# Feed-forward phase: SBUF pool order and placement, a separate pool for one W2 block, later loading of the LayerNorm-2 vectors

A Trainium2 kernel in Tile, reviewed for correctness before it was run.

## The reference

~~~python
import math
import jax
import jax.numpy as jnp
from jax import lax
import numpy as np
D_MODEL = 1024
BATCH = 1
SEQ = 1024
DEPTH = 1
DEC_BATCH = 1
DEC_SEQ = 1024
PAST_LEN = 128
HEAD_DIM = 64
A_GROUPS = ((128, 1), (512, 4), (2048, 16))
A_HEADS_PER_GROUP = 4
A_HEADS = A_HEADS_PER_GROUP * len(A_GROUPS)
A_WIDTH = A_HEADS * HEAD_DIM
A_OUT = A_HEADS_PER_GROUP * HEAD_DIM
A_QBLOCK = 64
B_HEADS = 8
B_WIDTH = B_HEADS * HEAD_DIM
GRID_W = 64
NA_ROWS = 8
NA_COLS = 16
NA_QROWS = 8
NA_QCOLS = 16
ROPE_THETA = 500000.0
ROPE_DIMS = HEAD_DIM // 4
D_FF = 4 * D_MODEL
IN_COLS = 3 * A_WIDTH + 3 * B_WIDTH + 2 * D_MODEL
LN_EPS = 1e-5
DEEPNORM_ALPHA = (2.0 * DEPTH) ** 0.25
DEEPNORM_BETA = (8.0 * DEPTH) ** -0.25
NEG_INF = -1e30
kernel_name = "hybrid_dilated_neighbourhood_encoder"
def layer_norm(x, g, b):
    xf = x.astype(jnp.float32)
    mu = jnp.mean(xf, axis=-1, keepdims=True)
    var = jnp.mean(jnp.square(xf - mu), axis=-1, keepdims=True)
    y = (xf - mu) * lax.rsqrt(var + LN_EPS) * g.astype(jnp.float32) + b.astype(jnp.float32)
    return y.astype(x.dtype)
def partial_rope(x):
    s = x.shape[1]
    half = ROPE_DIMS // 2
    inv = ROPE_THETA ** (-jnp.arange(half, dtype=jnp.float32) / half)
    ang = jnp.arange(s, dtype=jnp.float32)[:, None] * inv[None, :]
    cos = jnp.cos(ang)[None, :, None, :]
    sin = jnp.sin(ang)[None, :, None, :]
    xr = x[..., :ROPE_DIMS].astype(jnp.float32)
    x1, x2 = xr[..., :half], xr[..., half:]
    rot = jnp.concatenate([x1 * cos - x2 * sin, x1 * sin + x2 * cos], axis=-1).astype(x.dtype)
    return jnp.concatenate([rot, x[..., ROPE_DIMS:]], axis=-1)
def dilated_window_attention(q, k, v, window, dilation):
    b, s, h, dh = q.shape
    p = window // (2 * dilation)
    l = s // dilation
    qb = math.gcd(A_QBLOCK, l)
    nb = l // qb
    span = qb + 2 * p
    def to_sub(t):
        return t.reshape(b, l, dilation, h, dh).transpose(0, 2, 1, 3, 4)
    qs = to_sub(q).reshape(b, dilation, nb, qb, h, dh)
    pad = ((0, 0), (0, 0), (p, p), (0, 0), (0, 0))
    ks = jnp.pad(to_sub(k), pad)
    vs = jnp.pad(to_sub(v), pad)
    idx = jnp.arange(nb)[:, None] * qb + jnp.arange(span)[None, :]
    kb = jnp.take(ks, idx, axis=2)
    vb = jnp.take(vs, idx, axis=2)
    scores = jnp.einsum('brnqhd,brnkhd->brnhqk', qs, kb,
                        preferred_element_type=jnp.float32) * (dh ** -0.5)
    off = jnp.arange(span)[None, :] - p - jnp.arange(qb)[:, None]
    key_pos = idx - p
    in_seq = (key_pos >= 0) & (key_pos < l)
    valid = (jnp.abs(off) <= p)[None, :, :] & in_seq[:, None, :]
    scores = jnp.where(valid[None, None, :, None, :, :], scores, NEG_INF)
    m = jnp.max(scores, axis=-1, keepdims=True)
    e = jnp.exp(scores - m)
    den = jnp.sum(e, axis=-1, keepdims=True)
    o = jnp.einsum('brnhqk,brnkhd->brnqhd', e / den, vb.astype(jnp.float32))
    lse = (m + jnp.log(den))[..., 0]
    o = o.reshape(b, dilation, l, h, dh).transpose(0, 2, 1, 3, 4).reshape(b, s, h, dh)
    lse = lse.transpose(0, 1, 2, 4, 3).reshape(b, dilation, l, h).transpose(0, 2, 1, 3).reshape(b, s, h)
    return o, lse
def mixer_a(qa, ka, va):
    qa = partial_rope(qa)
    ka = partial_rope(ka)
    outs, lses = [], []
    for g, (window, dilation) in enumerate(A_GROUPS):
        sl = slice(g * A_HEADS_PER_GROUP, (g + 1) * A_HEADS_PER_GROUP)
        o, lse = dilated_window_attention(qa[:, :, sl], ka[:, :, sl], va[:, :, sl], window, dilation)
        outs.append(o)
        lses.append(lse)
    o = jnp.stack(outs, axis=0)
    w = jax.nn.softmax(jnp.stack(lses, axis=0), axis=0)
    return jnp.sum(w[..., None] * o, axis=0)
def neighbourhood_attention(q, k, v, rpb):
    b, s, h, dh = q.shape
    rows = s // GRID_W
    kh, kw = min(NA_ROWS, rows), NA_COLS
    qr, qc = math.gcd(NA_QROWS, rows), NA_QCOLS
    ksr, ksc = min(qr + kh - 1, rows), min(qc + kw - 1, GRID_W)
    nrb, ncb = rows // qr, GRID_W // qc
    r_idx = jnp.arange(rows)
    c_idx = jnp.arange(GRID_W)
    win_r = jnp.clip(r_idx - kh // 2, 0, rows - kh)
    win_c = jnp.clip(c_idx - kw // 2, 0, GRID_W - kw)
    key_r = jnp.minimum(win_r[::qr], rows - ksr)[:, None] + jnp.arange(ksr)[None, :]
    key_c = jnp.minimum(win_c[::qc], GRID_W - ksc)[:, None] + jnp.arange(ksc)[None, :]
    def gather_kv(t):
        t = t.reshape(b, rows, GRID_W, h, dh)
        t = jnp.take(jnp.take(t, key_r, axis=1), key_c, axis=3)
        return t.transpose(0, 1, 3, 2, 4, 5, 6).reshape(b, nrb, ncb, ksr * ksc, h, dh)
    kg = gather_kv(k)
    vg = gather_kv(v)
    qg = q.reshape(b, nrb, qr, ncb, qc, h, dh).transpose(0, 1, 3, 2, 4, 5, 6).reshape(b, nrb, ncb, qr * qc, h, dh)
    q_r = r_idx.reshape(nrb, qr)
    q_c = c_idx.reshape(ncb, qc)
    wr = win_r.reshape(nrb, qr)[:, :, None]
    wc = win_c.reshape(ncb, qc)[:, :, None]
    kr = key_r[:, None, :]
    kc = key_c[:, None, :]
    ok_r = (kr >= wr) & (kr < wr + kh)
    ok_c = (kc >= wc) & (kc < wc + kw)
    dr = jnp.clip(kr - q_r[:, :, None] + NA_ROWS - 1, 0, 2 * NA_ROWS - 2)
    dc = jnp.clip(kc - q_c[:, :, None] + NA_COLS - 1, 0, 2 * NA_COLS - 2)
    bias = rpb.astype(jnp.float32)[:, dr[:, :, :, None, None, None], dc[None, None, None, :, :, :]]
    ok = ok_r[:, :, :, None, None, None] & ok_c[None, None, None, :, :, :]
    bias = jnp.where(ok[None], bias, NEG_INF)
    bias = bias.transpose(1, 4, 0, 2, 5, 3, 6).reshape(nrb, ncb, h, qr * qc, ksr * ksc)
    scores = jnp.einsum('bnmqhd,bnmkhd->bnmhqk', qg, kg,
                        preferred_element_type=jnp.float32) * (dh ** -0.5) + bias[None]
    probs = jax.nn.softmax(scores, axis=-1)
    o = jnp.einsum('bnmhqk,bnmkhd->bnmqhd', probs, vg.astype(jnp.float32))
    o = o.reshape(b, nrb, ncb, qr, qc, h, dh).transpose(0, 1, 3, 2, 4, 5, 6)
    return o.reshape(b, s, h * dh)
def encoder_layer(x, w_in, b_gate, w_branch_a, w_branch_b, w_out, rpb,
                  ln1_g, ln1_b, w_ff1, b_ff1, w_ff2, b_ff2, ln2_g, ln2_b):
    bsz, seq, _ = x.shape
    proj = jnp.einsum('bsd,df->bsf', x, w_in)
    a, c = A_WIDTH, B_WIDTH
    cuts = [a, 2 * a, 3 * a, 3 * a + c, 3 * a + 2 * c, 3 * a + 3 * c, 3 * a + 3 * c + D_MODEL]
    qa, ka, va, qb, kb, vb, ga, gb = jnp.split(proj, cuts, axis=-1)
    ya = mixer_a(qa.reshape(bsz, seq, A_HEADS, HEAD_DIM),
                 ka.reshape(bsz, seq, A_HEADS, HEAD_DIM),
                 va.reshape(bsz, seq, A_HEADS, HEAD_DIM))
    ya = ya.reshape(bsz, seq, A_OUT).astype(x.dtype) @ w_branch_a
    yb = neighbourhood_attention(qb.reshape(bsz, seq, B_HEADS, HEAD_DIM),
                                 kb.reshape(bsz, seq, B_HEADS, HEAD_DIM),
                                 vb.reshape(bsz, seq, B_HEADS, HEAD_DIM), rpb)
    yb = yb.astype(x.dtype) @ w_branch_b
    merged = jax.nn.sigmoid(ga + b_gate[0]) * ya + jax.nn.sigmoid(gb + b_gate[1]) * yb
    x = layer_norm(DEEPNORM_ALPHA * x + merged @ w_out, ln1_g, ln1_b)
    hid = jnp.square(jax.nn.relu(x @ w_ff1 + b_ff1))
    x = layer_norm(DEEPNORM_ALPHA * x + hid @ w_ff2 + b_ff2, ln2_g, ln2_b)
    return x
def setup_inputs(seed: int = 0) -> dict:
    key = jax.random.key(seed)
    ks = jax.random.split(key, 16)
    def nrm(k, shape, scale):
        return jax.random.normal(k, shape, jnp.float32) * scale
    return {
        'x_prompt': nrm(ks[0], (BATCH, SEQ, D_MODEL), 1.0),
        'x_sample': nrm(ks[1], (DEC_BATCH, DEC_SEQ, D_MODEL), 1.0),
        'w_in': nrm(ks[2], (DEPTH, D_MODEL, IN_COLS), D_MODEL ** -0.5),
        'b_gate': nrm(ks[3], (DEPTH, 2, D_MODEL), 0.1),
        'w_branch_a': nrm(ks[4], (DEPTH, A_OUT, D_MODEL), A_OUT ** -0.5),
        'w_branch_b': nrm(ks[5], (DEPTH, B_WIDTH, D_MODEL), B_WIDTH ** -0.5),
        'w_out': nrm(ks[6], (DEPTH, D_MODEL, D_MODEL), DEEPNORM_BETA * D_MODEL ** -0.5),
        'rel_pos_bias': nrm(ks[7], (DEPTH, B_HEADS, 2 * NA_ROWS - 1, 2 * NA_COLS - 1), 0.1),
        'ln1_g': 1.0 + nrm(ks[8], (DEPTH, D_MODEL), 0.02),
        'ln1_b': nrm(ks[9], (DEPTH, D_MODEL), 0.02),
        'w_ff1': nrm(ks[10], (DEPTH, D_MODEL, D_FF), D_MODEL ** -0.5),
        'b_ff1': nrm(ks[11], (DEPTH, D_FF), 0.02),
        'w_ff2': nrm(ks[12], (DEPTH, D_FF, D_MODEL), DEEPNORM_BETA * D_FF ** -0.5),
        'b_ff2': nrm(ks[13], (DEPTH, D_MODEL), 0.02),
        'ln2_g': 1.0 + nrm(ks[14], (DEPTH, D_MODEL), 0.02),
        'ln2_b': nrm(ks[15], (DEPTH, D_MODEL), 0.02),
    }
def reference(x_prompt, x_sample, w_in, b_gate, w_branch_a, w_branch_b, w_out, rel_pos_bias,
              ln1_g, ln1_b, w_ff1, b_ff1, w_ff2, b_ff2, ln2_g, ln2_b):
    y_prompt = x_prompt
    y_sample = x_sample
    for layer in range(DEPTH):
        p = (w_in[layer], b_gate[layer], w_branch_a[layer], w_branch_b[layer], w_out[layer],
             rel_pos_bias[layer], ln1_g[layer], ln1_b[layer], w_ff1[layer], b_ff1[layer],
             w_ff2[layer], b_ff2[layer], ln2_g[layer], ln2_b[layer])
        y_prompt = encoder_layer(y_prompt, *p)
        y_sample = encoder_layer(y_sample, *p)
    return (y_prompt, y_sample)
_drawn_inputs = setup_inputs
def setup_inputs(seed=0):
    import zlib
    import numpy as np
    out = dict(_drawn_inputs(seed))
    spreads = {}
    factors = {'b_gate': 25.655,
     'rel_pos_bias': 8.0,
     'ln1_g': 7.681,
     'ln1_b': 7.326,
     'b_ff1': 19.572,
     'b_ff2': 120.487,
     'ln2_g': 24.19,
     'ln2_b': 23.892}
    for name, (base, spread) in spreads.items():
        noise = np.random.default_rng([zlib.crc32(name.encode()), seed]).standard_normal(out[name].shape)
        drawn = base * np.exp(spread * noise) if base else spread * noise
        out[name] = jnp.asarray(drawn.astype(out[name].dtype))
    for name, factor in factors.items():
        out[name] = (out[name] * factor).astype(out[name].dtype)
    return out
~~~

## The kernel before

This version passed the check below.

Parts that the change does not touch are left out, as marked.

~~~python
from contextlib import ExitStack
import numpy as np
import concourse.bass as bass
import concourse.tile as tile
from concourse import mybir
from concourse._compat import with_exitstack
F32 = mybir.dt.float32
F32R = mybir.dt.float32r
AF = mybir.ActivationFunctionType
ALU = mybir.AluOpType
PSUM = bass.MemoryType.PSUM
DRAM = bass.MemoryType.DRAM
PSB = (2, 3, 1)
TC_KW = {"schedule_with_timeline_sim": True}
P = 128
T = 1024
D = 1024
KT = D // P
FF = 4096
ALPHA = 2.0 ** 0.25
EPS = 1e-5
NEG = -1e30
VA, VB, QA, KA, QB, KB, GA, GB = 1536, 3328, 0, 768, 2304, 2816, 3840, 4864
DIL = (1, 4, 16)
CB_TYPE = (0, 1, 1, 2)
CB_C0 = (0, 8, 24, 40)
TYPE_W = (24, 32, 24)
TYPE_DC = (23, 15, 15)
NROW = 12
MOFF = (0, 288, 672, 960, 1248, 1632)
PR, PC = 23, 47
# ... lines 32 to 68 left out
def encoder_kernel(ctx, tc, xs, w_in, b_gate, w_a, w_b, w_out, rpb, ln1_g, ln1_b, w1, b1, w2, b2,
                   ln2_g, ln2_b, ident_d, rope_d, maska_d, maskb_d, outs):
    nc = tc.nc
    def pool(name, bufs=1, side=None, space=None):
        kw = {} if space is None else {"space": space}
        if space is not DRAM:
            kw["reuse_waits"] = "tile"
        if side is not None:
            kw["side"] = side
        return tc.alloc_tile_pool(name=name, bufs=bufs, **kw)
    def f(ap):
        return ap.bitcast(F32)
    def rev(v, dim):
        step, n = v.ap[dim]
        return bass.AP(tensor=v.tensor, offset=v.offset + step * (n - 1),
                       ap=[[-step, n] if i == dim else list(d) for i, d in enumerate(v.ap)])
    def sub(eng, out, a, b):
        eng.tensor_tensor(out, a, b, op=ALU.subtract)
# ... lines 87 to 90 left out
    const = ctx.enter_context(tc.tile_pool(name="const", bufs=1))
    ident = const.tile([P, P], F32, name="ident")
    nc.sync.dma_start(ident, ident_d)
    bg = const.tile([P, 2, KT], F32, name="bg")
    gb1 = const.tile([P, 2, KT], F32, name="gb1")
    b1t = const.tile([P, FF // P], F32, name="b1t")
    mhalf = const.tile([P, 1], F32, name="mhalf")
    nc.gpsimd.memset(mhalf, -0.5)
    lnc = const.tile([P, 3], F32, name="lnc")
    for i, v in enumerate((-1.0 / 32, EPS, 32.0)):
        nc.gpsimd.memset(lnc[:, i:i + 1], v)
    dram = ctx.enter_context(tc.tile_pool(name="dram", bufs=1, space=DRAM))
    vd = [dram.tile([10, 1152, 256], F32, name=f"vd{b}") for b in range(len(xs))]
    abd = [dram.tile([6, P, T], F32, name=f"abd{b}") for b in range(len(xs))]
    std = [dram.tile([2, 3, 32, P], F32, name=f"std{b}") for b in range(len(xs))]
    wd = [dram.tile([2, 3, 2, T], F32, name=f"wd{b}") for b in range(len(xs))]
    gd = [dram.tile([2, KT, P, T], F32, name=f"gd{b}") for b in range(len(xs))]
    hidd = [dram.tile([FF // 256, 7, P, 512], F32, name=f"hidd{b}") for b in range(len(xs))]
    resd = [dram.tile([8, P, D], F32, name=f"resd{b}") for b in range(len(xs))]
    agd = dram.tile([2, D], F32, name="agd")
    rawd = [dram.tile([4, P, 2, 4, P], F32, name=f"rawd{b}") for b in range(len(xs))]
    prd = dram.tile([8, PR, PC], F32, name="prd")
    ud = [dram.tile([16, 8 * PR, TYPE_W[ty]], F32, name=f"ud{ty}") for ty in range(3)]
    bmd = [dram.tile([8, 2, P, NROW * TYPE_W[ty]], F32, name=f"bmd{ty}") for ty in range(3)]
    def bias_tables():
        bp = pool("biasprep", side="right")
        rp = bp.tile([8, PR, PC], F32, name="rp")
        nc.gpsimd.memset(rp, 0.0)
        rq = bp.tile([8, 15, 31], F32, name="rq")
# ... lines 120 to 128 left out
    def mask_tables():
        mbp = pool("maskb", side="right")
        maskb = mbp.tile([P, 1920], F32, name="maskb")
        nc.sync.dma_start(maskb, maskb_d)
        btp = pool("btm", 6, side="right")
        for ty in range(3):
# ... lines 135 to 137 left out
            for h in range(8):
                for rh in range(2):
                    t = btp.tile([P, 384], F32, name="bt", tag="bt")
# ... lines 141 to 147 left out
    big = ctx.enter_context(tc.tile_pool(name="big", bufs=1, reuse_waits="tile"))
    sm = ctx.enter_context(tc.tile_pool(name="small", bufs=8, reuse_waits="tile"))
    def bigT():
        return [(big.tile([P, KT, 512], F32R, name=f"bh{h}", tag=f"bh{h}"),
                 big.tile([P, KT, 512], F32R, name=f"bl{h}", tag=f"bl{h}")) for h in range(2)]
    def wunit(parts):
        hi = wup.tile([P, KT, P], F32R, name="whi", tag="whi")
        lo = wup.tile([P, KT, P], F32R, name="wlo", tag="wlo")
        k0 = 0
        for src in parts:
            for j in range(0, src.shape[0] // P, 4):
                k = min(4, src.shape[0] // P - j)
                raw = wrw.tile([P, 4, P], F32, name="wraw", tag="wraw")
# ... lines 161 to 170 left out
    def transposes(src, pst, dh, dl, c0):
        for q in range(2):
            pt = pst.tile([P, 4, P], F32, name="pt", tag="pt")
# ... lines 174 to 178 left out
    def layer_norm(z, g, bb, last=0, lnt=None):
        g, bb = (t.rearrange("p (j c) -> p j c", j=2) for t in (g, bb))
        mv = sm.tile([P, 2], F32, name="mv", tag="mv")
        if last:
            junk = lnt.tile([P, 2, 512], F32, name="junk", tag="x")
            ss = sm.tile([P, 6], F32, name="ss", tag="ss")
# ... lines 185 to 195 left out
        st = sm.tile([P, 2, 6], F32, name="bst", tag="bst")
# ... lines 197 to 199 left out
        rs = sm.tile([P, 1], F32, name="rs", tag="rs")
        nc.vector.tensor_scalar(rs, mv[:, 1:2], EPS, None, op0=ALU.add)
        rs2 = sm.tile([P, 1], F32, name="rs2", tag="rs2")
# ... lines 203 to 205 left out
    def normalise(z):
        mv = sm.tile([P, 2], F32, name="mv", tag="mv")
        st = sm.tile([P, 2, 6], F32, name="bst", tag="bst")
# ... lines 209 to 211 left out
        rs = sm.tile([P, 1], F32, name="rs", tag="rs")
        nc.vector.tensor_scalar(rs, mv[:, 1:2], EPS, None, op0=ALU.add)
        rs2 = sm.tile([P, 1], F32, name="rs2", tag="rs2")
        nc.gpsimd.tensor_tensor(rs2, rs, mhalf, op=ALU.pow)
        nb = sm.tile([P, 1], F32, name="nb", tag="nb")
        nc.vector.tensor_scalar(nb, mv[:, 0:1], rs2[:, 0:1], -1.0, op0=ALU.mult, op1=ALU.mult)
        nc.scalar.activation(z, z, AF.Identity, bias=nb, scale=rs2)
    def bcast(pl, vec, name):
        t = pl.tile([P, D], F32, name=name)
# ... lines 221 to 223 left out
    for b, x in enumerate(xs):
# ... lines 225 to 235 left out
        wv = [[vp.tile([P, KT, 512], F32R, name=f"wv{i % 2}{s}", tag=f"wv{i % 2}{s}") for s in range(2)] for i in (1, 0)][::-1]
        def load_v(i):
            col, npair, p0 = groups[i]
            n = npair * P
            if i == 2:
                wv.append([vp.tile([P, KT, 512], F32R, name=f"wv0{s}", tag=f"wv0{s}") for s in range(2)])
            for k in range(KT):
                raw = vrp.tile([P, 512], F32, name="wvr", tag="wvr")
# ... lines 244 to 247 left out
        for i in range(8):
            xt = xp.tile([P, D], F32, name="xt", tag="x")
# ... lines 250 to 253 left out
        if b > 0:
            for t in range(4):
                finish(1, t)
            lnp.release()
            accp.release()
        if b == 0:
            with tc.issue_after(ins.ins):
# ... lines 261 to 264 left out
                agb = const.tile([P, 3, KT], F32, name="agb")
# ... lines 266 to 271 left out
        vz = vtp.tile([64, 256], F32, name="vz", tag="vt")
# ... lines 273 to 276 left out
        for gi, (col, npair, p0) in enumerate(groups):
# ... lines 278 to 284 left out
            for i in range(8):
                ps = psv.tile([P, 512], F32, name="psv", tag="psv")
# ... lines 287 to 290 left out
                vt = vtp.tile([P, 8, 2, 64], F32R, name="vt", tag="vt")
# ... lines 292 to 303 left out
        rope = rop.tile([P, 2, T], F32, name="rope")
        maska = rop.tile([P, 512], F32, name="maska")
# ... lines 306 to 311 left out
        kz = [kzp.tile([P, T], F32R, name=f"kz{s}") for s in range(2)]
# ... lines 313 to 327 left out
        def head_unit(S, n, mask, stc, norm, e0, e1):
            pr = smp.tile([P, 384], F32, name="smk", tag="smk")
# ... lines 330 to 332 left out
            nm = sm.tile([P, 1], F32, name="nm", tag="nm")
# ... lines 334 to 339 left out
            if norm:
                rd = sm.tile([P, 1], F32, name="rd", tag="rd")
# ... lines 342 to 344 left out
        def qk_tiles():
            q2 = [qk.tile([P, T], F32R, name=f"qs{s}", tag=f"qs{s}") for s in range(2)]
            k2 = [qk.tile([P, T], F32R, name=f"kk{s}", tag=f"kk{s}") for s in range(2)]
            return q2, k2, kz
        def split_qk(kind, dst, src):
            for hd in range(2):
                d0, d1 = (slice(0, 64), slice(64, 128)) if hd == 0 else (slice(64, 128), slice(0, 64))
                hi = dst[hd][d0]
                lo = dst[hd][d1] if kind == 0 else dst[2 + hd][d0]
                nc.scalar.copy(hi, src[d0])
                sub(nc.gpsimd if kind == 0 else nc.vector, lo, src[d0], f(hi))
                if kind == 1:
                    nc.vector.tensor_copy(dst[hd][d1], f(hi))
        gate_units = [(s, nt) for nt in range(KT) for s in range(2)]
        def gates(n):
            for _ in range(n):
# ... lines 361 to 363 left out
                gt = xp.tile([P, T], F32, name="gt", tag="x")
                for h in range(2):
                    ps = pmm.tile([P, 512], F32, name="pmm", tag="pmm")
# ... lines 367 to 369 left out
        for jj in range(2):
            og = [ogp.tile([P, T], F32, name=f"og{g}", tag=f"og{g}") for g in range(3)]
            for g in range(3):
# ... lines 373 to 375 left out
                for kind, col, scale in ((0, QA, 0.125), (1, KA, 1.0)):
                    c0 = col + pair * P
                    wu = wunit([w_in[:, c0:c0 + P]])
                    for h in range(2):
                        ps = pmm.tile([P, 512], F32, name="pmm", tag="pmm")
                        mmT(ps, wu, *xT[h])
                        r0 = rp_.tile([P, 512], F32, name="r0", tag="r0")
                        r1 = ap.tile([P, 512], F32, name="r1", tag="r1")
# ... lines 384 to 392 left out
                        r0v = r0.rearrange("p (j r) -> p j r", r=dil)
                        split_qk(kind, [perm(t) for t in (qs if kind == 0 else kk + kl)], r0v)
                gates(1)
                stat = pp.tile([P, 32], F32, name="stat", tag="stat")
                vts = {}
                def vchunk(c):
                    q4 = c // 4
                    if q4 not in vts:
                        vt = vch.tile([P, 4, 256], F32R, name="vt", tag="vt")
# ... lines 402 to 405 left out
                        elif g == 1:
                            v = src[64:64 + T, :].rearrange("(a p r) f -> p r a f", a=2, r=4)
                            for r in range(2):
                                nc.sync.dma_start(f(vt[:, 2 * r:2 * r + 2]), v[:, 2 * q4 + r])
                        else:
                            v = src[64:64 + T, :].rearrange("(i u r) f -> r i u f", u=8, r=2)
                            for r in range(2):
# ... lines 413 to 415 left out
                for u in range(8):
# ... lines 417 to 419 left out
                    elif g == 1:
                        ks, n, ch = 256 * (u // 2), 256, (2 * (u // 2), 2 * (u // 2) + 1)
                        mk = maska[:, 0:256] if u % 2 else maska[:, 128:384]
                    else:
                        ks, n, ch = P * u, P, (u,)
                        mk = maska[:, 384:512]
                    nch = len(ch)
                    e0, e1 = 64 if g == 0 and u == 0 else 0, 192 if g == 0 and u == 7 else n
                    S = pss.tile([P, 2, 256], F32, name="S", tag="S")
                    pt = pspt.tile([P, 4, P], F32, name="pt", tag="pt")
# ... lines 430 to 438 left out
                    if uu == 0:
                        po = pspo.tile([P, 2, 2, P], F32, name="po", tag="po")
                        pth = pp.tile([P, 2, 4, P], F32R, name="pth", tag="pth")
                        ptl = pp.tile([P, 2, 4, P], F32R, name="ptl", tag="ptl")
                    ptv = pt[:, :2 * nch].rearrange("p (h j) q -> p h j q", h=2)
                    if g == 1:
                        ph, pl = (t.rearrange("p h (j u) q -> p h j u q", j=2)[:, :, :, uu] for t in (pth, ptl))
                    else:
                        ph, pl = (t[:, :, nch * uu:nch * uu + nch] for t in (pth, ptl))
                    nc.scalar.copy(ph, ptv)
# ... lines 449 to 453 left out
                    elif g == 1:
                        work = ((u - 1, 0, 0, 2), (u, 2, 0, 2))
                    else:
                        work = ((u - 1, 0, 0, 1), (u, 1, 1, 1))
                    for hd in range(2):
# ... lines 459 to 466 left out
                    if g < 2:
                        tmp = tp.tile([64, 2, 2, P], F32, name="tmp", tag="tmp")
                        nc.scalar.copy(tmp, po[64:128])
                    for hd in range(2):
# ... lines 471 to 474 left out
                        elif g == 1:
                            dst = o.rearrange("p (j r) -> p r j", r=4)[:, u // 2]
                            view = lambda t: t.rearrange("p u q -> p (u q)")
                        else:
                            dst = o.rearrange("p (i r) -> p r i", r=16)[:, 2 * (u - 1):2 * (u + 1)]
                            view = lambda t: t.rearrange("p u (r i) -> p (u r) i", r=2)
                        if g < 2:
                            nc.vector.tensor_tensor(dst, view(po[0:64, hd]), view(tmp[:, hd]), op=ALU.add)
                        elif hd == 0:
                            nc.scalar.copy(dst, view(po[0:64, hd]))
                        else:
                            nc.vector.tensor_copy(dst, view(po[0:64, hd]))
                pst = pspt.tile([32, P], F32, name="pst", tag="pt")
                nc.tensor.transpose(pst, stat, ident)
                stt = pp.tile([32, P], F32, name="stt", tag="stt")
# ... lines 490 to 492 left out
            for st in range(2):
                sg = smp.tile([16, 3, P], F32, name="sg", tag="smk")
# ... lines 495 to 501 left out
                na = smp.tile([16, 3, P], F32, name="na", tag="smk")
# ... lines 503 to 507 left out
            mb = smp.tile([16, P], F32, name="mb", tag="smk")
# ... lines 509 to 520 left out
            for g in range(3):
                wt = xp.tile([P, T], F32, name="wt", tag="x")
# ... lines 523 to 535 left out
        for hp in range(4):
            qs, kk, kl = qk_tiles()
            for kind, col in ((0, QB), (1, KB)):
                c0 = col + hp * P
                wu = wunit([w_in[:, c0:c0 + P]])
                for h in range(2):
                    ps = pmm.tile([P, 512], F32, name="pmm", tag="pmm")
                    mmT(ps, wu, *xT[h])
                    hs = slice(512 * h, 512 * (h + 1))
                    if kind == 0:
                        r0 = rp_.tile([P, 512], F32, name="r0", tag="r0")
                        nc.scalar.activation(r0, ps, AF.Copy, scale=0.125)
                        split_qk(0, [t[:, hs].rearrange("p (c r q) -> p c r q", c=4, r=8) for t in qs],
                                 rev(r0.rearrange("p (r c q) -> p c r q", r=8, c=4), 2))
                    else:
                        split_qk(1, [t[:, hs] for t in kk + kl], ps)
            gates(1)
            kv = [t.rearrange("p (r c) -> p r c", c=64) for t in kk + kl]
            ob = obp.tile([P, T], F32, name="ob", tag="ob")
            bt = {}
            for c2 in range(2):
                vts = []
                for cb in (2 * c2, 2 * c2 + 1):
                    w, c0 = TYPE_W[CB_TYPE[cb]], CB_C0[cb]
                    vt = vch.tile([P, 4, 256], F32R, name="vt", tag="vt")
# ... lines 561 to 564 left out
                for hd in range(2):
                    d0 = slice(64 * hd, 64 * hd + 64)
                    po = pspo.tile([P, 2, 2, P], F32, name="po", tag="po")
                    for ci in range(2):
# ... lines 569 to 572 left out
                        pth = pp.tile([P, 4, 2, P], F32R, name="pth", tag="pth")
                        ptl = pp.tile([P, 4, 2, P], F32R, name="ptl", tag="ptl")
                        for rh in range(2):
                            if (ty, hd, rh) not in bt:
                                t = btp.tile([P, 384], F32, name="bt", tag="bt")
                                nc.sync.dma_start(t[:, :n], bmd[ty][2 * hp + hd, rh])
                                bt[ty, hd, rh] = t
                            S = pss.tile([P, 384], F32, name="S", tag="S")
# ... lines 581 to 585 left out
                            st2 = sm.tile([P, 2], F32, name="st2", tag="st2")
                            pr = head_unit(S, n, bt[ty, hd, rh], (st2[:, 0:1], st2[:, 1:2]), True, 0, n)
                            pt = pspt.tile([P, 3, P], F32, name="pt", tag="pt")
# ... lines 589 to 595 left out
                    tmp = tp.tile([64, 2, 2, P], F32, name="tmp", tag="tmp")
# ... lines 597 to 616 left out
        abt = [abp.tile([P, 6, T], F32R, name=f"ab{s}") for s in range(2)]
# ... lines 618 to 620 left out
        for kt in range(6):
            for h in range(2):
                hs = slice(512 * h, 512 * (h + 1))
                raw = wrw.tile([P, 512], F32, name="abraw", tag="wraw")
# ... lines 625 to 628 left out
        for nt in range(KT):
            ns = slice(nt * P, (nt + 1) * P)
            wu = wunit([w_a[:, ns], w_b[:, ns]])
            sg = [sgp.tile([P, T], F32, name=f"sg{s}", tag=f"sg{s}") for s in range(2)]
# ... lines 633 to 635 left out
            for h in range(2):
                hs = slice(512 * h, 512 * (h + 1))
                py = [pga.tile([P, 512], F32, name=f"py{s}", tag=f"py{s}") for s in range(2)]
# ... lines 639 to 648 left out
        wup.release()
        awp = pool("w1top", 2, side="right")
        opp = pool("w1op", 3, side="right")
        opq = pool("w1oq", 1, side="right")
        zp = pool("z", 4, side="right")
        ttp = pool("tt", 2, side="right")
        z0p = pool("z0", 4, side="right")
        pst = pool("ps_t2", 2, space=PSUM)
        pso = pool("ps_o", 4, space=PSUM)
        def split(oh, ol, src, eng):
            nc.scalar.copy(oh, src)
            sub(eng, ol, src, f(oh))
        def w1_top(p):
            top = awp.tile([P, KT, P], F32, name="w1t", tag="w1t")
            nc.sync.dma_start(top, w1[:, 2 * p * P:(2 * p + 1) * P].rearrange("(k p) c -> p k c", p=P))
            return top
        def w1_ops(src, eng):
            oh = opp.tile([P, KT, P], F32R, name="oh", tag="oh")
            ol = opp.tile([P, KT, P], F32R, name="ol", tag="ol")
            split(oh, ol, src, eng)
            return oh, ol
        xb = {1: [t[:, :4] for t in mT[0]], 2: [t[:, 4:] for t in mT[0]], 6: [t[:, :4] for t in mT[1]], 5: [t[:, 4:] for t in mT[1]]}
        def transposed(z):
            pts = []
            for q in range(2):
                pt = pst.tile([P, 512], F32, name="pt", tag="pt").rearrange("p (j c) -> p j c", j=4)
                for j in range(4):
                    nc.tensor.transpose(pt[:, j], z[:, q, j * P:(j + 1) * P], ident)
                pts.append(pt)
            xr = xp.tile([P, 2, 4, P], F32, name="xr", tag="x")
            for q in range(2):
                for j in range(4):
                    k = 4 * q + j
                    nc.scalar.activation(xr[:, q, j], pts[q][:, j], AF.Identity, bias=gb1[:, 1, k:k + 1], scale=gb1[:, 0, k:k + 1])
            return xr
        def blocks0(i, z):
            xr = transposed(z)
            for q, m in enumerate((1, 2)):
                oh, ol = (t[:, :, i * P:(i + 1) * P] for t in xb[m])
                split(oh, ol, xr[:, q], nc.vector)
            nc.sync.dma_start(rawd[b][i], xr)
        def sums1(i, z):
            rt = ttp.tile([P, 2, 4, P], F32, name="rt", tag="rt")
            nc.sync.dma_start(rt, rawd[b][i])
            xr = transposed(z)
            ta = ttp.tile([P, 4, P], F32, name="ta", tag="ta")
            sub(nc.vector, rt[:, 0], xr[:, 0], rt[:, 0])
            sub(nc.vector, ta, xr[:, 1], xr[:, 0])
            sub(nc.vector, xr[:, 0], xr[:, 1], rt[:, 0])
            sub(nc.vector, rt[:, 1], rt[:, 1], xr[:, 0])
            return {3: xr[:, 1], 5: rt[:, 0], 6: xr[:, 0], 7: ta, 4: rt[:, 1]}
        def blocks1(i, srcs, ms):
            for m in ms:
                split(xb[m][0][:, :, i * P:(i + 1) * P], xb[m][1][:, :, i * P:(i + 1) * P], srcs[m], nc.vector)
        zs = [pl.tile([P, 2, 512], F32, name="z", tag="z") for pl in (z0p, zp) for _ in range(4)]
        sums = []
        def follow(it):
            nc.sync.dma_start(resd[b][it], zs[it].rearrange("p j c -> p (j c)"))
            if it < 4:
                blocks0(it, zs[it])
            elif it < 6:
                sums.append(sums1(it - 4, zs[it]))
                blocks1(it - 4, sums[-1], (6, 5))
        for it in range(8):
            nc.sync.dma_start(zs[it], x[it * P:(it + 1) * P, :].rearrange("p (j c) -> p j c", j=2))
        for nh in range(2):
            wo = []
            for k in range(KT):
                raw = wrw.tile([P, 512], F32, name="wor", tag="wraw")
                nc.sync.dma_start(raw, w_out[k * P:(k + 1) * P, nh * 512:(nh + 1) * 512])
                wh = wop.tile([P, 512], F32R, name="woh", tag="woh")
                wl = wop.tile([P, 512], F32R, name="wol", tag="wol")
                split(wh, wl, raw, nc.vector)
                wo.append((wh, wl))
            for h in range(2):
                pss = [pso.tile([P, 512], F32, name="pso", tag="pso") for _ in range(4)]
                order = [(k, i) for k in range(KT) for i in range(4)]
                if nh == 1:
                    order.sort(key=lambda o: o[1])
                for k, i in order:
                    cs = slice(i * P, (i + 1) * P)
                    mm3(pss[i], mT[h][0][:, k, cs], mT[h][1][:, k, cs], *wo[k], k == 0, k == KT - 1)
                    if k < KT - 1:
                        continue
                    it = 4 * h + i
                    nc.vector.scalar_tensor_tensor(zs[it][:, nh], in0=zs[it][:, nh], scalar=ALPHA, in1=pss[i],
                                                   op0=ALU.mult, op1=ALU.add)
                    if nh == 1:
                        normalise(zs[it])
                        if it > 1:
                            follow(it - 2)
        z0p.release()
        wop.release()
        wrw.release()
        pso.release()
        xbp = pool("xtb")
        for m in (7, 3, 4):
            xb[m] = [xbp.tile([P, 4, 512], F32R, name=f"t{m}{s}", tag=f"t{m}{s}") for s in range(2)]
        for it in (6, 7):
            follow(it)
        for i in range(2):
            blocks1(i, sums[i], (7, 3, 4))
        for i in range(2, 4):
            sums.append(sums1(i, zs[4 + i]))
            blocks1(i, sums[i], (6, 5))
        for i in range(2, 4):
            blocks1(i, sums[i], (7, 3, 4))
        c11p = pool("c11", 4)
        bop = pool("w1bot", 1)
        sp_ = pool("w1s", 1)
        psx = pool("ps_x", 4, space=PSUM)
        psy = pool("ps_y", 1, space=PSUM)
        psz = pool("ps_z", 1, space=PSUM)
        NP = FF // 256
        EARLY = 4
        def prod(ps, w, x, start):
            for k in range(4):
                mm3(ps, w[0][:, k], w[1][:, k], x[0][:, k], x[1][:, k], start and k == 0, k == 3, skip=True)
        def relu2(t, src, ft):
            nc.scalar.activation(t, src, AF.Relu, bias=b1t[:, ft:ft + 1], scale=1.0)
            nc.scalar.activation(t, t, AF.Square)
        def put(p, m, t):
            nc.sync.dma_start(hidd[b][p, m - 1], t)
        def job_a(p, top):
            o = w1_ops(top, nc.vector)
            px = psx.tile([P, 512], F32, name="px", tag="px")
            prod(px, [t[:, :4] for t in o], xb[1], True)
            pl, tag = ((psz, "pz"), (psy, "py"))[p % 2 if p < EARLY else 0]
            pz = pl.tile([P, 512], F32, name=tag, tag=tag)
            prod(pz, [t[:, 4:] for t in o], xb[2], True)
            c11 = c11p.tile([P, 512], F32, name="c11", tag="c11")
            nc.scalar.copy(c11, px)
            nc.vector.tensor_tensor(c11, c11, pz, op=ALU.add)
            return px, c11
        early = [job_a(p, w1_top(p)) for p in range(EARLY)]
        ttp.release()
        zp.release()
        pup = pool("pu", 1, side="right")
        htp = pool("ht", 8, side="right")
        def job_b(p, top, px, c11):
            bot = bop.tile([P, KT, P], F32, name="w1b", tag="w1b")
            nc.sync.dma_start(bot, w1[:, (2 * p + 1) * P:(2 * p + 2) * P].rearrange("(k p) c -> p k c", p=P))
            ss = sp_.tile([P, 4, 4, P], F32, name="ss", tag="ss")
            s2, s1, s3, s4 = (ss[:, i] for i in range(4))
            a11, a12, a21, a22 = top[:, :4], top[:, 4:], bot[:, :4], bot[:, 4:]
            nc.vector.tensor_tensor(s1, a21, a22, op=ALU.add)
            sub(nc.vector, s2, s1, a11)
            sub(nc.vector, s3, a11, a21)
            sub(nc.vector, s4, a12, s2)
            o65 = w1_ops(ss[:, 0:2].rearrange("p i k c -> p (i k) c"), nc.vector)
            o73 = w1_ops(ss[:, 2:4].rearrange("p i k c -> p (i k) c"), nc.vector)
            o4 = [opq.tile([P, 4, P], F32R, name=f"o4{s}", tag=f"o4{s}") for s in range(2)]
            split(*o4, a22, nc.vector)
            relu2(c11, c11, 2 * p)
            put(p, 1, c11)
            u2, u3, p5 = (pup.tile([P, 512], F32, name=n, tag=n) for n in ("u2", "u3", "p5"))
            prod(px, [t[:, :4] for t in o65], xb[6], False)
            nc.scalar.copy(u2, px)
            py = psy.tile([P, 512], F32, name="py", tag="py")
            prod(py, [t[:, 4:] for t in o65], xb[5], True)
            nc.scalar.copy(p5, py)
            prod(px, [t[:, :4] for t in o73], xb[7], False)
            nc.scalar.copy(u3, px)
            prod(py, [t[:, 4:] for t in o73], xb[3], False)
            c12, c21, c22, h1, h2, h3, h4 = (htp.tile([P, 512], F32, name="ht", tag="ht") for _ in range(7))
            nc.vector.tensor_tensor(c12, u2, py, op=ALU.add)
            relu2(c12, c12, 2 * p)
            nc.vector.tensor_tensor(c22, u3, p5, op=ALU.add)
            relu2(c22, c22, 2 * p + 1)
            prod(px, o4, xb[4], False)
            relu2(c21, px, 2 * p + 1)
            put(p, 4, c22)
            put(p, 2, c21)
            nc.vector.tensor_tensor(h1, c12, c22, op=ALU.add)
            put(p, 5, h1)
            sub(nc.vector, h2, h1, c11)
            put(p, 6, h2)
            sub(nc.vector, h3, c11, c12)
            put(p, 7, h3)
            sub(nc.vector, h4, c21, h2)
            put(p, 3, h4)
        for p in range(EARLY):
            job_b(p, w1_top(p), *early[p])
        for p in range(EARLY, NP):
            top = w1_top(p)
            job_b(p, top, *job_a(p, top))
            i = p - EARLY
            if i < 8:
                ns = slice(512 * (i // 4), 512 * (i // 4 + 1))
                its = slice(2 * (i % 4), 2 * (i % 4) + 2)
                gt = xp.tile([P, 2, 512], F32, name="rg", tag="x")
                for j in range(2):
                    v = agd[j, ns]
                    nc.sync.dma_start(gt[:, j], bass.AP(tensor=v.tensor, offset=v.offset, ap=[[0, P], [1, 512]]))
                rt = xp.tile([P, 2, 512], F32, name="rr", tag="x")
                nc.sync.dma_start(rt, resd[b][its, :, ns].rearrange("t p c -> p t c"))
                for j in range(2):
                    nc.gpsimd.tensor_tensor(rt[:, j], rt[:, j], gt[:, 0], op=ALU.mult)
                    nc.gpsimd.tensor_tensor(rt[:, j], rt[:, j], gt[:, 1], op=ALU.add)
                nc.sync.dma_start(resd[b][its, :, ns].rearrange("t p c -> p t c"), rt)
        psz.release()
        psy.release()
        psx.release()
        for q in (htp, pup, opq, opp, awp, sp_, bop, c11p, xbp):
            q.release()
        if b + 1 < len(xs):
            wrw = pool("wraw", 3)
        accp = pool("acc")
        lnp = pool("ln2")
        ac0p = pool("acc0")
        acc = [pl.tile([P, 4, 2, 512], F32, name=f"acc{i}") for i, pl in enumerate((ac0p, accp))]
        g2, bb2 = bcast(lnp, ln2_g, "g2"), bcast(lnp, ln2_b, "bb2")
        w2a = pool("w2a", 2, side="right")
        hrp = pool("hr", 4, side="right")
        w2r = pool("w2r", 2, side="right")
        rsp = pool("res", 3, side="right")
        jkp = pool("junk", side="right")
        psx = pool("ps_x", 4, space=PSUM)
        psr = pool("ps_r", 2, space=PSUM)
        nch = NP // 4
        px = [None] * 4
        def finish(h, t, b=b, acc=acc, g2=g2, bb2=bb2, jkp=jkp):
            z = acc[h][:, t]
            layer_norm(z, g2, bb2, not h, jkp)
            nc.sync.dma_start(outs[b][(4 * h + t) * P:(4 * h + t + 1) * P, :].rearrange("p (j c) -> p j c", j=2), z)
        for c in range(nch):
            last = c == nch - 1
            w2v = w2[8 * c * P:8 * (c + 1) * P, :].rearrange("(u q j p) d -> u j p q d", u=2, j=2, p=P)
            rw, ops = [{}, {}], {}
            def operands(n, m, u):
                w = rw[u]
                for j, d in {1: ((0, 0),), 2: ((1, 0),), 6: ((0, 1), (1, 1))}.get(m, ()):
                    w[j, d] = (w2r if j + d else w2a).tile([P, 2, 512], F32, name=f"rw{j}{d}", tag=f"rw{j}{d}")
                    nc.sync.dma_start(w[j, d], w2v[u, j, :, :, 512 * d:512 * (d + 1)])
                b11, b12, b21, b22 = (w.get(i) for i in ((0, 0), (0, 1), (1, 0), (1, 1)))
                eng = nc.gpsimd if c or u else nc.vector
                if m == 6:
                    for i in (5, 6):
                        w[i] = w2r.tile([P, 2, 512], F32, name=f"ts{i}", tag=f"ts{i}")
                    sub(eng, w[5], b12, b11)
                    sub(eng, w[6], b22, w[5])
                elif m == 7:
                    sub(eng, b12, b22, b12)
                elif m == 4:
                    sub(eng, b21, b21, w[6])
                src = {1: b11, 2: b21, 3: b22, 7: b12, 4: b21}.get(m)
                src = w[m] if src is None else src
                p = 4 * c + 2 * u
                pl, tag = (hrp, "hr") if c + n else (xp, "x")
                hr = pl.tile([P, 2, 512], F32, name="hr", tag=tag)
                nc.sync.dma_start(hr, hidd[b][p:p + 2, m - 1].rearrange("q p t -> p q t"))
                tag = ("bh0", "bl0", "bh1", "bl1")[(14 * c + 2 * n + u) % 4]
                o = ops[m, u] = big.tile([P, 4, 2, 512], F32R, name=tag, tag=tag)
                split(o[:, 0], o[:, 1], hr, nc.vector)
                split(o[:, 2], o[:, 3], src, nc.vector)
            def product(m, t):
                if m == 1:
                    px[t] = psx.tile([P, 512], F32, name="px", tag="px")
                if m in (1, 6, 7, 4):
                    ps = px[t]
                else:
                    pl, tag = ((pst, "pt"), (psr, "pr"))[t % 2]
                    ps = pl.tile([P, 512], F32, name=tag, tag=tag)
                cs = slice(t * P, (t + 1) * P)
                for u in range(2):
                    o = ops[m, u]
                    for q in range(2):
                        mm3(ps, o[:, 0, q, cs], o[:, 1, q, cs], o[:, 2, q], o[:, 3, q], m not in (6, 7, 4) and u + q == 0,
                            u + q == 2, skip=True)
                for s_ in {1: (0,), 2: (0,), 6: (1,), 5: (1, 3), 3: (1,), 7: (3,), 4: (2,)}[m]:
                    a = acc[s_ // 2][:, t, s_ % 2]
                    r = a
                    if c == 0 and (m, s_) in ((1, 0), (6, 1), (5, 3), (4, 2)):
                        r = rsp.tile([P, 512], F32, name="r", tag="r")
                        ns = slice(512 * (s_ % 2), 512 * (s_ % 2 + 1))
                        nc.sync.dma_start(r, resd[b][t + 4 * (s_ // 2), :, ns])
                    nc.vector.tensor_tensor(a, r, ps, op=ALU.add)
                if last and (m == 3 or m == 4 and b + 1 == len(xs)):
                    finish(m == 4, t)
            for n, m in enumerate((1, 2, 6, 5, 3, 7, 4)):
                for u in range(2):
                    operands(n, m, u)
                if not last or n < 5:
                    for t in range(4):
                        product(m, t)
            if last:
                for t in range(4):
                    product(7, t)
                    product(4, t)
        psr.release()
        psx.release()
        pst.release()
        for q in (jkp, rsp, w2r, hrp, w2a, ac0p):
            q.release()
        if b + 1 == len(xs):
            lnp.release()
            accp.release()
    xp.release()
_INS = ['x_prompt', 'x_sample', 'w_in', 'b_gate', 'w_branch_a', 'w_branch_b', 'w_out', 'rel_pos_bias',
        'ln1_g', 'ln1_b', 'w_ff1', 'b_ff1', 'w_ff2', 'b_ff2', 'ln2_g', 'ln2_b']
_OUTS = [((1, T, D), 'float32'), ((1, T, D), 'float32')]
def _consts():
    return {'ident': np.eye(P, dtype=np.float32), 'rope': _rope_tables(), 'maska': _masks_a(), 'maskb': _masks_b()}
def _body(tc, ins, outs):
    a = [ap[0] for ap in ins[:16]]
    encoder_kernel(tc, a[:2], *a[2:], *ins[16:], [o[0] for o in outs])
def kernel(**inputs):
    import numpy as _np
    import concourse.bacc as _bacc
    import concourse.tile as _tile
    from concourse import mybir as _mybir
    from concourse.bass_utils import run_bass_kernel_spmd as _run
    nc = _bacc.Bacc("TRN2", target_bir_lowering=False, num_devices=1)
    arrays, args = {}, []
    given = {name: _np.ascontiguousarray(inputs[name]) for name in _INS}
    given.update(_consts())
    for name, a in given.items():
        arrays[f"in_{name}_dram"] = a
        args.append(nc.dram_tensor(f"in_{name}_dram", a.shape, _mybir.dt.from_np(a.dtype), kind="ExternalInput").ap())
    outs = []
    for i, (shape, dtype) in enumerate(_OUTS):
        dt = _mybir.dt.from_np(_np.dtype(dtype))
        outs.append(nc.dram_tensor(f"out_{i}_dram", shape, dt, kind="ExternalOutput").ap())
    with _tile.TileContext(nc, **TC_KW) as tc:
        _body(tc, args, outs)
    r = _run(nc, [arrays], core_ids=[0])
    return tuple(r.results[0][f"out_{i}_dram"] for i in range(len(_OUTS)))
~~~

## The change

The change rearranges the left-hand pool stack around the two feed-forward matmuls, so that pools opened for the second matmul land on memory that the first one frees early. The `c11` pool moves to the top of the stack, the `xtb` tiles are laid out in another order, and the `rw10` weight block gets its own pool `w2b` behind a small pad. The LayerNorm-2 gain and bias broadcasts are deferred to the last chunk, where `finish` first needs them. The arithmetic is meant to stay the same.

~~~diff
--- before.py
+++ after.py
@@ -741,9 +741,9 @@
         wop.release()
         wrw.release()
         pso.release()
         xbp = pool("xtb")
-        for m in (7, 3, 4):
+        for m in (4, 3, 7):
             xb[m] = [xbp.tile([P, 4, 512], F32R, name=f"t{m}{s}", tag=f"t{m}{s}") for s in range(2)]
         for it in (6, 7):
             follow(it)
         for i in range(2):
@@ -752,11 +752,11 @@
             sums.append(sums1(i, zs[4 + i]))
             blocks1(i, sums[i], (6, 5))
         for i in range(2, 4):
             blocks1(i, sums[i], (7, 3, 4))
-        c11p = pool("c11", 4)
         bop = pool("w1bot", 1)
         sp_ = pool("w1s", 1)
+        c11p = pool("c11", 4)
         psx = pool("ps_x", 4, space=PSUM)
         psy = pool("ps_y", 1, space=PSUM)
         psz = pool("ps_z", 1, space=PSUM)
         NP = FF // 256
@@ -848,17 +848,19 @@
                 nc.sync.dma_start(resd[b][its, :, ns].rearrange("t p c -> p t c"), rt)
         psz.release()
         psy.release()
         psx.release()
-        for q in (htp, pup, opq, opp, awp, sp_, bop, c11p, xbp):
+        for q in (htp, pup, opq, opp, awp, c11p, sp_, bop, xbp):
             q.release()
         if b + 1 < len(xs):
             wrw = pool("wraw", 3)
         accp = pool("acc")
         lnp = pool("ln2")
         ac0p = pool("acc0")
         acc = [pl.tile([P, 4, 2, 512], F32, name=f"acc{i}") for i, pl in enumerate((ac0p, accp))]
-        g2, bb2 = bcast(lnp, ln2_g, "g2"), bcast(lnp, ln2_b, "bb2")
+        padp = pool("pad")
+        padp.tile([P, 512], F32, name="pad")
+        w2b = pool("w2b", 2)
         w2a = pool("w2a", 2, side="right")
         hrp = pool("hr", 4, side="right")
         w2r = pool("w2r", 2, side="right")
         rsp = pool("res", 3, side="right")
@@ -866,20 +868,22 @@
         psx = pool("ps_x", 4, space=PSUM)
         psr = pool("ps_r", 2, space=PSUM)
         nch = NP // 4
         px = [None] * 4
-        def finish(h, t, b=b, acc=acc, g2=g2, bb2=bb2, jkp=jkp):
+        def finish(h, t):
             z = acc[h][:, t]
             layer_norm(z, g2, bb2, not h, jkp)
             nc.sync.dma_start(outs[b][(4 * h + t) * P:(4 * h + t + 1) * P, :].rearrange("p (j c) -> p j c", j=2), z)
         for c in range(nch):
             last = c == nch - 1
+            if last:
+                g2, bb2 = bcast(lnp, ln2_g, "g2"), bcast(lnp, ln2_b, "bb2")
             w2v = w2[8 * c * P:8 * (c + 1) * P, :].rearrange("(u q j p) d -> u j p q d", u=2, j=2, p=P)
             rw, ops = [{}, {}], {}
             def operands(n, m, u):
                 w = rw[u]
                 for j, d in {1: ((0, 0),), 2: ((1, 0),), 6: ((0, 1), (1, 1))}.get(m, ()):
-                    w[j, d] = (w2r if j + d else w2a).tile([P, 2, 512], F32, name=f"rw{j}{d}", tag=f"rw{j}{d}")
+                    w[j, d] = (w2r if d else w2b if j else w2a).tile([P, 2, 512], F32, name=f"rw{j}{d}", tag=f"rw{j}{d}")
                     nc.sync.dma_start(w[j, d], w2v[u, j, :, :, 512 * d:512 * (d + 1)])
                 b11, b12, b21, b22 = (w.get(i) for i in ((0, 0), (0, 1), (1, 0), (1, 1)))
                 eng = nc.gpsimd if c or u else nc.vector
                 if m == 6:
@@ -937,9 +941,9 @@
                     product(4, t)
         psr.release()
         psx.release()
         pst.release()
-        for q in (jkp, rsp, w2r, hrp, w2a, ac0p):
+        for q in (jkp, rsp, w2r, hrp, w2a, w2b, padp, ac0p):
             q.release()
         if b + 1 == len(xs):
             lnp.release()
             accp.release()
~~~

## The check

The check is the build for the chip, then a run in the instruction-level simulator with its race detector on. The run must end, and the outputs must be finite and agree with the reference within bounds. The ways it can end:

A. it passes
B. a data race: two accesses to the same memory (SBUF, PSUM or DRAM) that nothing orders, a PSUM bank conflict among them
C. a semaphore race: a wait that different increments can meet, or an increment or clear that is not ordered with a wait and can change what the wait sees
D. deadlock or hang: instructions wait on each other for ever, whether the build finds the cycle, the simulator stops, or the run times out
E. NaN or inf turns up in an output or on the way
F. wrong values: finite, but they differ from the reference by more than the check allows
G. a read of memory that was never written or still holds another tile's data, or an access out of bounds
H. the build refuses the kernel: no space, an operand or instruction that the hardware rules do not allow, or a check of the builder such as low-precision accumulation
I. the chip stops the program with an error

## The review, before the run

**Least trusted place: `finish` and its captured variables.** The old signature was `def finish(h, t, b=b, acc=acc, g2=g2, bb2=bb2, jkp=jkp)`. The new one is `def finish(h, t)`. With `g2` and `bb2` loaded later, their defaults could not stay, but all five were dropped. Every name is now read from `encoder_kernel`'s scope at call time.

The calls, with `len(xs) == 2`:
- b = 0, last chunk: the condition `m == 3 or m == 4 and b + 1 == len(xs)` holds only for m == 3. So `finish(False, t)` runs for four t and writes `outs[0]` rows 0–511.
- Start of the b = 1 trip: `if b > 0: for t in range(4): finish(1, t)` runs the deferred half of the first sequence.
- b = 1, last chunk: m == 3 and m == 4 both call `finish`, which writes `outs[1]` rows 0–511 and 512–1023.

In the deferred calls each captured name resolves as follows:
- `acc` is still the first sequence's list, because it is rebound only in the later feed-forward phase. Safe.
- `g2` and `bb2` are still the first sequence's tiles. `lnp` and `accp` are released only after these calls. Safe.
- `jkp` is a released pool, but `layer_norm(z, g2, bb2, not h, jkp)` passes last = False for h = 1. The visible use of `lnt` is under `if last`. Safe.
- `b` is the loop variable of `for b, x in enumerate(xs)`, and it is already 1. The destination `outs[b][(4 * h + t) * P:...]` is therefore `outs[1]`, not `outs[0]`.

The first sequence's rows 512–1023 go to `outs[1]`. The second sequence later overwrites them with its own correct rows. No other visible DMA writes `outs[0]` rows 512–1023, so half of the first output is never written. The simulator holds NaN there, and the finiteness check on the output should fail. If the output buffer were zeroed beforehand, the failure would be wrong values instead.

**Double write of `outs[1]` rows 512–1023.** The early DMA reads `acc[1]`. `accp` is then released, and whatever reuses that memory must wait for the DMA. The second write comes at the end of the b = 1 trip, behind all of that work. A race report is unlikely.

**Pool stack.** The left order is now `xbp, bop, sp_, c11p`, and the release order is `c11p, sp_, bop, xbp`. In the second phase `ac0p, padp, w2b` are released as `w2b, padp, ac0p`. Both are last-in, first-out.

**`xb` tile order.** The tags `t{m}{s}` are distinct, so (4, 3, 7) changes addresses only. All later uses go through `xb[m]`.

**`w2b` slots.** `w2r if d else w2b if j else w2a` sends (0,0) to `w2a`, (1,0) to `w2b`, and (0,1) and (1,1) to `w2r`. `rw10` has two buffers, one per u. It is written at m = 2, updated in place at m = 4, and next allocated at m = 2 of the following chunk. This is the same rotation as before, so no slot cycle appears.

**Space.** `w2r` loses a 2 × 4 KiB tag and `w2b` gains 8 KiB. The pad adds 2 KiB per partition, since 512 fp32 is 2048 bytes. The total looks near the roughly 208 KiB that the Trainium skill's SBUF page gives as usable, but the growth is small. The pad tile is never accessed, so it cannot cause an unwritten read.

**Late broadcasts.** `bcast(lnp, ...)` runs at the top of the last chunk, before any `finish` called in that chunk. `lnp` is open throughout. The operands are written before they are read.

**Numerics and PSUM.** Accumulation flags, bank use and the product order are untouched.

Chances: A 1%, B 4%, C 0%, D 2%, E 72%, F 14%, G 4%, H 3%, I 0%.

Forecast: E.

## The result

The version produced NaN or inf.

~~~text
output 0 (1, 1024, 1024): relative error nan (under 2e-2 is asked for); farthest at (0, 512, 0): nan for 1.9001719951629639; 524288 of 1048576 elements are not finite
output 1 (1, 1024, 1024): relative error 8.941e-07 (under 2e-2 is asked for); farthest at (0, 321, 724): -46.338985443115234 for -46.3391227722168
~~~

## The repair

A later version passed the same check. Against the failing version:

~~~diff
--- before.py
+++ after.py
@@ -863,22 +863,22 @@
         w2a = pool("w2a", 2, side="right")
         hrp = pool("hr", 4, side="right")
         w2r = pool("w2r", 2, side="right")
         rsp = pool("res", 3, side="right")
         jkp = pool("junk", side="right")
         psx = pool("ps_x", 4, space=PSUM)
         psr = pool("ps_r", 2, space=PSUM)
         nch = NP // 4
         px = [None] * 4
-        def finish(h, t):
+        def finish(h, t, out=outs[b]):
             z = acc[h][:, t]
             layer_norm(z, g2, bb2, not h, jkp)
-            nc.sync.dma_start(outs[b][(4 * h + t) * P:(4 * h + t + 1) * P, :].rearrange("p (j c) -> p j c", j=2), z)
+            nc.sync.dma_start(out[(4 * h + t) * P:(4 * h + t + 1) * P, :].rearrange("p (j c) -> p j c", j=2), z)
         for c in range(nch):
             last = c == nch - 1
             if last:
                 g2, bb2 = bcast(lnp, ln2_g, "g2"), bcast(lnp, ln2_b, "bb2")
             w2v = w2[8 * c * P:8 * (c + 1) * P, :].rearrange("(u q j p) d -> u j p q d", u=2, j=2, p=P)
             rw, ops = [{}, {}], {}
             def operands(n, m, u):
                 w = rw[u]
                 for j, d in {1: ((0, 0),), 2: ((1, 0),), 6: ((0, 1), (1, 1))}.get(m, ()):
~~~

## Why

**The fault.** The old signature `def finish(h, t, b=b, acc=acc, g2=g2, bb2=bb2, jkp=jkp)` fixed five values when the `def` line ran. The change moves the `g2, bb2 = bcast(...)` line to the last chunk, below the `def`. On the b = 0 trip those two names have no value yet at the `def`, so they could no longer be defaults. The changed line reads `def finish(h, t):`, which drops `b`, `acc` and `jkp` as well. Each name is then looked up in `encoder_kernel` when `finish` is called.

**Order of events.**
- b = 0, last chunk: the condition `m == 3 or m == 4 and b + 1 == len(xs)` holds for m == 3 only, because `len(xs)` is 2. `finish(False, t)` runs four times with `b` equal to 0 and writes rows 0–511 of `outs[0]`.
- b = 1, start of the trip: the block under `if b > 0:` calls `finish(1, t)` for t = 0 to 3. It is meant to store the second half of the first sequence. `for b, x in enumerate(xs)` has already set `b` to 1, so `outs[b]` is `outs[1]`. The data are the first sequence's `acc[1]`, and the rows, `(4 * 1 + t) * P` onward, are 512–1023.
- b = 1, last chunk: `finish` runs for m == 3 and m == 4 and writes all 1024 rows of `outs[1]`.

Nothing shown writes rows 512–1023 of `outs[0]`. That is 512 × 1024 = 524288 elements, exactly the count in the message for output 0. The farthest element, `(0, 512, 0)`, is the first of that region. Memory never written holds NaN in the simulator, so the error is `nan`.

Output 1 agrees to 8.941e-07. The stray rows were overwritten by that sequence's own rows, and the right values were there at the end.

**The repair.** Two lines change. `def finish(h, t, out=outs[b]):` evaluates `outs[b]` when the `def` runs, once per trip, so the deferred calls keep the first output. The store uses `out[...]` in place of `outs[b][...]`. This cures the fault: the missing rows are now written, and the stray write to `outs[1]` is gone.

The repair leaves `acc`, `g2`, `bb2` and `jkp` to be read at call time, and it passes. Late reading of those names is therefore not the fault. At the deferred calls `acc`, `g2` and `bb2` still name the first sequence's tiles. They are rebound only later in the second trip, and `lnp` and `accp` are released after the calls.

**What has nothing to do with it.** The repair keeps the new `xb` tile order, the moved `c11p`, the `pad` and `w2b` pools, the new release orders and the late broadcasts. The later version passes with all of them.

**Not settled.** The runs do not show whether an explicit dependency ordered the two writes to rows 512–1023 of `outs[1]`. They show that no race was the reported result and that the final values are right. A version that restores only `b=b` to the signature would be expected to pass in the same way (not run).

## On a chip

Yes: the destination is fixed when the program is built, so a chip would also store the first sequence's rows 512–1023 into the second output and never write them in the first. Those rows would keep whatever the output buffer held before, which need not be NaN. This rests on the code; nothing shown says what a chip's output buffer holds at the start.

## The review in hindsight

The review named the cause and the letter. The deciding step was to list the calls of `finish` trip by trip, including the deferred ones, and then resolve each dropped default at the deferred call. That separated the harmless names (`acc`, `g2`, `bb2`, `jkp`) from the harmful one: "`b` is the loop variable of `for b, x in enumerate(xs)`, and it is already 1". It also predicted that `outs[1]` would come out right because its rows are written again, and the run agrees.

Two side points were closed more loosely. For the double write of `outs[1]`, the review names the wait on reuse of the `accp` memory, but "behind all of that work" does not trace how that wait reaches the second store. For space, "The total looks near the roughly 208 KiB" is an impression with no sum of the open pools behind it. Neither affected the forecast.

## What to carry to other kernels

When default arguments are removed from a nested function, find every place that calls it, and look above all for calls made after the loop has moved to its next trip. Resolve each formerly bound name at that call, the loop index included, and ask which buffer the store then hits. A wrong index in a deferred store can show twice: one region is never written, and another is written twice. A count of non-finite elements that equals a whole block of rows is a reason to look for a missing store.
